# A change to a kernel

A Trainium2 kernel in raw Bass. Each change is traced through the code before it is run; then its result is given, and at the end why.

## The inputs

From the reference program:

~~~python
D_MODEL = 1024
BATCH = 1
SEQ = 256
DEPTH = 1
DEC_BATCH = 8
DEC_SEQ = 1
PAST_LEN = 2048
PAGE_SIZE = 128
HEAD_DIM = 64
N_HEADS = 8
ATTN_W = N_HEADS * HEAD_DIM
N_IDX_HEADS = 8
IDX_DIM = 64
TOPK_MAX = 256
N_MEM = 256
N_MEM_HEADS = 4
MEM_W = N_MEM_HEADS * HEAD_DIM
CONV_W = 256
CONV_K = 3
N_BRANCH = 3
N_GROUPS = 4
EXPERTS_PER_GROUP = 8
N_EXPERTS = N_GROUPS * EXPERTS_PER_GROUP
TOP_E = 2
D_EXPERT = 256
ROPE_THETA = 10000.0
ALPHA = (2.0 * DEPTH) ** 0.25
BETA = (8.0 * DEPTH) ** -0.25
QBLOCK = 32
LN_EPS = 1e-5
NEG = -1e30
SPLIT_SIZES = (CONV_W, CONV_W, CONV_W, ATTN_W, ATTN_W, ATTN_W,
               N_IDX_HEADS * IDX_DIM, IDX_DIM, N_IDX_HEADS, MEM_W, N_BRANCH * D_MODEL)
D_IN = sum(SPLIT_SIZES)
kernel_name = "hybrid_conv_dsa_mem_hiermoe_step"
~~~

The reference program's inputs, by name, type and shape:

~~~text
x_prompt: float32 [1, 256, 1024]
x_sample: float32 [8, 1, 1024]
mem_prompt: float32 [1, 256, 1024]
cache_k: float32 [1, 160, 128, 8, 64]
cache_v: float32 [1, 160, 128, 8, 64]
cache_k_idx: float32 [1, 160, 128, 64]
state_conv: float32 [1, 8, 2, 256]
cache_mem_k: float32 [1, 8, 256, 4, 64]
cache_mem_v: float32 [1, 8, 256, 4, 64]
page_table: int32 [8, 16]
w_in: float32 [1, 1024, 6216]
b_gate: float32 [1, 3072]
conv_w: float32 [1, 3, 256]
w_br_conv: float32 [1, 256, 1024]
w_br_attn: float32 [1, 512, 1024]
w_br_mem: float32 [1, 256, 1024]
w_o: float32 [1, 1024, 1024]
w_mem_k: float32 [1, 1024, 256]
w_mem_v: float32 [1, 1024, 256]
ln1_g: float32 [1, 1024]
ln1_b: float32 [1, 1024]
w_group: float32 [1, 1024, 4]
b_group: float32 [1, 4]
w_expert: float32 [1, 1024, 32]
b_expert: float32 [1, 32]
w_up: float32 [1, 32, 1024, 512]
w_down: float32 [1, 32, 256, 1024]
ln2_g: float32 [1, 1024]
ln2_b: float32 [1, 1024]
~~~

## The kernel

This version passes the check below. Parts that the changes do not touch are left out, as marked.

~~~python
from contextlib import ExitStack
import concourse.bass as bass
import numpy as np
from concourse import mybir
F32 = mybir.dt.float32
I32 = mybir.dt.int32
U32 = mybir.dt.uint32
ALU = mybir.AluOpType
ACT = mybir.ActivationFunctionType
AX = mybir.AxisListType
D = 1024
KT = D // 128
# ... lines 13 to 23 left out
NE, GRP, EPG, DE = 32, 4, 8, 256
CAP = 32
QUADS = NE // 4
# ... lines 27 to 44 left out
PAIRS = QUADS // 2
# ... lines 46 to 94 left out
def layer(nc, a, o):
# ... lines 96 to 98 left out
    with ctx:
# ... lines 100 to 275 left out
        first_s, first_ps, first_sb = sem("first_s"), sem("first_ps"), sem("first_sb")
        mask_ready, pos_ps, route_ready = sem("mask_ready"), sem("pos_ps"), sem("route_ready")
        quad_in = [sem(f"quad_in{i}") for i in range(NWS)]
        pair_s, pair_g, gat_ps, gat_sb, gt_ps, gt_sb = (sem(n) for n in (
            "pair_s", "pair_g", "gat_ps", "gat_sb", "gt_ps", "gt_sb"))
        up_th, up_h, ht2_ps, ht2_sb, y_act, y_dve, comb, pad_h = (sem(n) for n in (
            "up_th", "up_h", "ht2_ps", "ht2_sb", "y_act", "y_dve", "comb", "pad_h"))
# ... lines 283 to 328 left out
        def _(sp):
# ... lines 330 to 333 left out
            for n in range(NU1):
# ... lines 335 to 337 left out
                elif NU_GATE <= old < NU_BR:
# ... lines 339 to 352 left out
            for n in range(QUADS * WPQ):
# ... lines 354 to 367 left out
            with sp.If(most > CAP):
                with sp.Fori(0, ROUNDS - 1) as r:
                    with sp.Fori(0, QUADS) as q:
                        for u in range(WPQ):
                            sp.wait_ge(used_w, WPQ * (QUADS * r + q) + (QUADS - 1) * WPQ + u + 1)
# ... lines 373 to 384 left out
        def _(pe):
# ... lines 386 to 389 left out
            for half in range(2):
                pe.wait_ge((x_in, x2_in)[half], 16)
                for k in range(4 * half, 4 * half + 4):
# ... lines 393 to 557 left out
            def gate_tile(n, then=None, part=None):
# ... lines 559 to 561 left out
                elif n < 2:
# ... lines 563 to 711 left out
                if k % 2 == 0:
                    pe.wait_ge(unit_sem(u), UC[u])
                return slot(unit_slot(u)).rearrange("p (k n) -> p k n", k=2)[:, k % 2, :]
            def wo_first(k):
                w = wo(k)
                pe.wait_ge(m_ready, k + 1)
                for dh in range(2):
                    last = mm(bank[dh][:, :], mT[k][:, 0:128], w[:, 512 * dh:512 * dh + 512],
                              start=(k == 0), stop=(k == KT - 1))
                return last
            pe.wait_ge(att_ready, 1)
            pe.wait_ge(at_oe, 6)
            for n in range(KT):
                branch_tile(2 * KT + n)
                if n:
                    wo_first(n - 1)
            wo_first(KT - 1).then_inc(wo_ps, 1)
            for k in range(KT):
                w = wo(k)
                for j in range(4):
                    last = mm(bank[4][32 * j:32 * j + NS, 0:256], mT[k][:, 256:264], w[:, 256 * j:256 * j + 256],
                              start=(k == 0), stop=(k == KT - 1))
            last.then_inc(wo_ps, 1)
            def wo_second(dh, k0, k1):
                for k in range(k0, k1):
                    last = mm(bank[2 + dh][:, :], mT[k][:, 128:256], wo(k)[:, 512 * dh:512 * dh + 512],
                              start=(k == 0), stop=(k == KT - 1))
                return last
            def r_turn(t, half):
                for k in range(4 * half, 4 * half + 4):
                    last = tr(bank[5 + half][:, 128 * (k % 4):128 * (k % 4) + 128], h3[:, t, 128 * k:128 * k + 128])
                last.then_inc(ht_ps, 1)
            def logits(t, out, k0=0, k1=KT):
                m = 128 if t < 2 else NS
                for k in range(k0, k1):
                    last = mm(out[0:m, :], hT[:, k, 128 * t:128 * t + m], wr[:, k, :], start=(k == 0), stop=(k == KT - 1))
                return last
            pe.wait_ge(r_ready, 1)
            r_turn(0, 0)
            r_turn(0, 1)
            wo_second(0, 0, KT).then_inc(wo_ps, 1)
            pe.wait_ge(r_ready, 2)
            for k in range(KT):
                last = tr(bank[7][:, 8 * k:8 * k + 8], h3[0:NS, 2, 128 * k:128 * k + 128], NS)
            last.then_inc(ht_ps, 1)
            pe.wait_ge(c_ready, 1)
            mm(bank[1][:, 0:72], ones[:, 0:128], wsum, start=True, stop=True).then_inc(c_ps, 1)
            pe.wait_ge(ht_sb, 3)
            logits(0, bank[0][:, 0:36])
            logits(2, bank[0][:, 72:108]).then_inc(lg_ps, 1)
            wo_second(1, 0, 4)
            pe.wait_ge(r_ready, 3)
            r_turn(1, 0)
            wo_second(1, 4, KT).then_inc(wo_ps, 1)
            pe.wait_ge(r_ready, 4)
            r_turn(1, 1)
            pe.wait_ge(ht_sb, 4)
            logits(1, bank[7][:, 128:164], 0, 4)
            pe.wait_ge(ht_sb, 5)
            logits(1, bank[7][:, 128:164], 4, KT).then_inc(lg_ps, 1)
            pe.wait_ge(mask_ready, 1)
            mask = rt[:, 0:96]
            mm(bank[1][:, 0:96], c("tri"), mask, start=True, stop=False)
            mm(bank[1][:, 32:96], ones[:, 0:128], mask[:, 0:64], start=False, stop=False)
            mm(bank[1][:, 64:96], ones[:, 0:128], mask[:, 0:32], start=False, stop=True).then_inc(pos_ps, 1)
            for t in range(3):
                last = mm(bank[0][:, 0:32], ones[:, 0:128], mask[:, 32 * t:32 * t + 32], start=(t == 0), stop=(t == 2))
            last.then_inc(cnt2_ps, 1)
            def first_gather(q, i):
                if i == 0:
                    pe.wait_ge(first_s, q + 1)
                if q == 0 and i == 0:
# ... lines 784 to 803 stand in the diff
                    for kk in range(2):
                        k = 4 * half + 2 * i + kk
                        for t in range(3):
                            last = mm(bank[6 + i][:, PC * kk:PC * kk + PC], h3[:, t, k::KT],
                                      Ssl[:, t, :], start=(t == 0), stop=(t == 2))
                    last.then_inc(gat_ps, 1)
            def up_unit(q, u):
                n = WPQ * q + u
                w4 = wslot[n % NWS].rearrange("p (j r n) -> p j r n", j=4, r=2)
                pe.wait_ge(quad_in[n % NWS], 16 * (n // NWS) + 16)
                for r in range(2):
                    k = 2 * u + r
                    for j in range(4):
                        s0 = 4 * CAP * (q % 2) + CAP * j
                        last = mm(bank[5][32 * j:32 * j + 32, :], xTe[q // 2 % 2][:, k, s0:s0 + CAP], w4[:, j, r, :],
                                  start=(k == 0), stop=(k == KT - 1))
# ... lines 820 to 828 stand in the diff
            def gate_turn(q):
                pe.wait_ge(pair_g, q // 2 + 1)
                for t in range(3):
                    m = 128 if t < 2 else NS
                    last = tr(bank[7][:, 128 * t:128 * t + m],
                              SG[0:m, t, 4 * CAP * (q % 2):4 * CAP * (q % 2) + 4 * CAP], m)
                last.then_inc(gt_ps, 1)
            def mid_turn(q):
                pe.wait_ge(up_h, q + 1)
                for f in range(2):
                    last = tr(bank[5][:, 128 * f:128 * f + 128], hmid[:, f::2])
                last.then_inc(ht2_ps, 1)
            def combine(q):
                pe.wait_ge(y_act, q + 1)
                pe.wait_ge(y_dve, q + 1)
                pe.wait_ge(gt_sb, q + 1)
                g_ = GT[q % 2]
                end = q == QUADS - 1
                for t in range(2):
                    for dh in range(2):
                        last = mm(bank[2 * t + dh][:, :], g_[:, 128 * t:128 * t + 128], Ysb[:, 512 * dh:512 * dh + 512],
                                  start=False, stop=end)
                    if end:
                        last.then_inc(comb, 1)
                for j in range(4):
                    last = mm(bank[4][32 * j:32 * j + 32, 0:256], g_[:, 256:288], Ysb[:, 256 * j:256 * j + 256],
                              start=False, stop=end)
                last.then_inc(more_c if end else comb, 1)
            def residual_in():
                pe.wait_ge(aid_ready, 1)
                for t in range(2):
                    for dh in range(2):
                        mm(bank[2 * t + dh][:, :], alpha_id, h3[:, t, 512 * dh:512 * dh + 512], start=True, stop=False)
                for j in range(4):
                    mm(bank[4][32 * j:32 * j + 32, 0:256], alpha_id[:, 0:32], h3[:, 2, 256 * j:256 * j + 256],
                       start=True, stop=False)
# ... lines 865 to 871 stand in the diff
                    pe.wait_ge(quad_in[n % NWS], 16 * (n // NWS) + 16)
                    for dh in range(2):
                        for j in range(4):
                            last = mm(bank[6 + dh][32 * j:32 * j + 32, :], hT2[:, f, 32 * j:32 * j + 32],
                                      w4[:, j, dh, :], start=(f == 0), stop=(f == 1))
                    last.then_inc(used_w, 1)
            first_gather(0, 0)
            first_gather(0, 1)
            for u in range(UPS):
                pe.wait_ge(first_sb, u + 1)
# ... lines 882 to 903 stand in the diff
                pe.wait_ge(more_s, it + 1)
                for t in range(3):
                    m = 128 if t < 2 else NS
                    tr(bank[5][:, 128 * t:128 * t + m], SG[0:m, t, 0:128], m)
                for k in range(KT):
                    for t in range(3):
                        last = mm(bank[6 + k // 4][:, 128 * (k % 4):128 * (k % 4) + 128], h3[:, t, k::KT],
                                  Ssl[:, t, 0:128], start=(t == 0), stop=(t == 2))
                last.then_inc(more_gx, 1)
                pe.wait_ge(more_xe, it + 1)
                for u in range(UPS):
                    w4 = wslot[RING6[u]].rearrange("p (j r n) -> p j r n", j=4, r=2)
                    pe.wait_ge(quad_in[RING6[u]], 16 * (QUADS * WPQ // NWS) + 16 * it + 16)
                    for r in range(2):
                        k = 2 * u + r
                        for j in range(4):
                            last = mm(bank[5][32 * j:32 * j + 32, :], xTe[0][:, k, 32 * j:32 * j + 32], w4[:, j, r, :],
                                      start=(k == 0), stop=(k == KT - 1))
                    last.then_inc(used_w, 1)
                pe.wait_ge(more_h, it + 1)
                for f in range(2):
                    last = tr(bank[5][:, 128 * f:128 * f + 128], hmid[:, f::2])
                last.then_inc(more_ht, 1)
                pe.wait_ge(more_hts, it + 1)
                for f in range(2):
                    w4 = wslot[RING6[UPS + f]].rearrange("p (j d n) -> p j d n", j=4, d=2)
                    pe.wait_ge(quad_in[RING6[UPS + f]], 16 * (QUADS * WPQ // NWS) + 16 * it + 16)
                    for dh in range(2):
                        for j in range(4):
                            last = mm(bank[6 + dh][32 * j:32 * j + 32, :], hT2[:, f, 32 * j:32 * j + 32],
                                      w4[:, j, dh, :], start=(f == 0), stop=(f == 1))
                    last.then_inc(used_w, 1)
                pe.wait_ge(more_y, it + 1)
                pe.wait_ge(more_add, it + 1)
                for t in range(2):
                    for dh in range(2):
                        mm(bank[2 * t + dh][:, :], GT[0][:, 128 * t:128 * t + 128], Ysb[:, 512 * dh:512 * dh + 512],
                           start=True, stop=True)
                for j in range(4):
                    last = mm(bank[4][32 * j:32 * j + 32, 0:256], GT[0][:, 256:288], Ysb[:, 256 * j:256 * j + 256],
                              start=True, stop=True)
                last.then_inc(more_c, 1)
            pe.wait_ge(route_ready, 1)
            most = pe.value_load(cnt_u[0:1, 0:1], min_val=0, max_val=SEQ + NS)
            with pe.If(most > CAP):
                with pe.Fori(0, ROUNDS - 1) as r:
                    with pe.Fori(0, QUADS) as q:
                        more(QUADS * r + q)
                pe.wait_ge(more_add, QUADS * (ROUNDS - 1) + 1)
                for t in range(2):
                    for dh in range(2):
                        mm(bank[2 * t + dh][:, :], ident, y3[:, t, 512 * dh:512 * dh + 512], start=True, stop=True)
                mm(bank[4][:, 0:256], ident, ys, start=True, stop=True).then_inc(back_ps, 1)
            pe.wait_ge(q_ready, 1)
            mm(bank[5][:, 0:2], fourth, stats[:, 48:50], start=True, stop=True).then_inc(q_ps, 1)
        @block.scalar
        def _(act):
            act.dma_start(ident, a["consts"][:, 0:128]).then_inc(id_in, 16)
            act.wait_ge(x2_in, 16)
            act.dma_start(cst[:, 128:nconst], a["consts"][:, 128:nconst]).then_inc(cst_in, 16)
            for p in (1, 3):
                act.wait_ge(xt_ps, p + 1)
                act.activation(xT[:, 2 * p:2 * p + 2, 0:256],
                               bank[XBANK[p]][:, :].rearrange("p (k n) -> p k n", k=2), ACT.Copy).then_inc(xt_sa, 1)
            act.wait_ge(unit_sem(1), UC[1])
            act.dma_start(state[0:NS, :], a["state_conv"][0].rearrange("b r n -> b (r n)")).then_inc(small_in, 16)
            act.dma_start(brow[0:24, :], a["b_gate"][0].rearrange("(c p) -> c p", p=128)).then_inc(small_in, 16)
            for i in range(2):
                act.dma_start(lnrow[8 * i:8 * i + 8, :], a[("ln1_g", "ln1_b")[i]][0].rearrange("(k p) -> k p", p=128))\
                    .then_inc(small_in, 16)
            with nc.allow_non_contiguous_dma(reason="six columns"):
                for cc in range(2):
# ... lines 976 to 1035 left out
            act.wait_ge(o_conv, 48)
            def exps(n):
                act.wait_ge(at_m, n + 1)
                st = 8 * (n % 3)
                for t in range(2):
                    s = P1[n % 3][:, 256 * t:256 * t + 256]
                    act.activation(s, s, ACT.Exp, bias=stats[:, st + t:st + t + 1],
                                   accum_out=stats[:, st + 2 + t:st + 3 + t]).then_inc(at_e, 1)
            exps(0)
            exps(1)
            for n in range(NMH + H):
                act.wait_ge(at_t, n + 1)
                if n >= 2:
                    act.wait_ge(at_v, n - 1)
                act.activation(P2[n % 2], bank[2 + n % 2][:, :], ACT.Copy).then_inc(at_pt, 1)
                if n == 0:
                    gate_out(11)
                for g in HEAD_TILES[n]:
                    gate_out(g)
                if n + 2 < NMH + H:
                    exps(n + 2)
            sample_exp(1, H, 17)
            act.wait_ge(sa_p, SA_VALUES)
            act.dma_start(xres[:, 0:2, :], a["x_prompt"][0].rearrange("(t p) n -> p t n", p=128)).then_inc(xres_in, 16)
            act.dma_start(xres[0:NS, 2, :], a["x_sample"].rearrange("b t n -> (b t) n")).then_inc(xres_in, 16)
            act.dma_start(lng, a["ln1_g"].broadcast_to([128, D])).then_inc(ln_in, 16)
            act.dma_start(lnb, a["ln1_b"].broadcast_to([128, D])).then_inc(ln_in, 16)
            act.dma_start(wr[:, :, 0:4], a["w_group"][0].rearrange("(k p) n -> p k n", p=128)).then_inc(ln_in, 16)
            act.dma_start(wr[:, :, 4:36], a["w_expert"][0].rearrange("(k p) n -> p k n", p=128)).then_inc(ln_in, 16)
            act.dma_start(rb[:, 0:4], a["b_group"].broadcast_to([128, 4])).then_inc(ln_in, 16)
            act.dma_start(rb[:, 4:36], a["b_expert"].broadcast_to([128, 32])).then_inc(ln_in, 16)
            act.wait_ge(xres_in, 32)
            act.activation(xres[:, 0:2, :], xres[:, 0:2, :], ACT.Copy, scale=ALPHA).then_inc(xr_ready, 1)
            act.activation(xres[0:NS, 2, :], xres[0:NS, 2, :], ACT.Copy, scale=ALPHA).then_inc(xr_ready, 1)
            def std(i, t):
                act.wait_ge(var_ready, i)
                m = 128 if t < 2 else NS
                act.activation(stats[0:m, 40 + t:41 + t], stats[0:m, 36 + t:37 + t], ACT.Sqrt).then_inc(std_ready, 1)
            def h_turned(i, t):
                for half in range(2):
                    act.wait_ge(ht_ps, i + half)
                    act.activation(hT[:, 4 * half:4 * half + 4, 128 * t:128 * t + 128],
                                   bank[5 + half][:, :].rearrange("p (k n) -> p k n", k=4), ACT.Copy).then_inc(ht_sb, 1)
            std(1, 0)
            h_turned(1, 0)
            std(2, 2)
            act.wait_ge(ht_ps, 3)
            act.activation(hT[:, :, 256:264], bank[7][:, 0:64].rearrange("p (k n) -> p k n", k=KT),
                           ACT.Copy).then_inc(ht_sb, 1)
            h_turned(4, 1)
            std(3, 1)
            act.wait_ge(e_ready, 1)
            act.activation(rt[:, 96:132], rt[:, 96:132], ACT.Exp).then_inc(exp_ready, 1)
            act.wait_ge(wo_ps, 4)
            act.dma_start(ln2g, a["ln2_g"].broadcast_to([128, D])).then_inc(ln2_in, 16)
            act.dma_start(ln2b, a["ln2_b"].broadcast_to([128, D])).then_inc(ln2_in, 16)
            for j in range(4):
                for name, dst in (("ln2_g", g4), ("ln2_b", b4)):
                    act.dma_start(dst[32 * j:32 * j + 32, :], a[name][:, 256 * j:256 * j + 256].broadcast_to([32, 256]))\
                        .then_inc(ln2_in, 16)
            def gathered(pair, half):
                for i in range(2):
                    act.wait_ge(gat_ps, 4 * (pair - 1) + 2 * half + i + 1)
                    k = 4 * half + 2 * i
                    act.activation(xTe[pair % 2][:, k:k + 2, :].rearrange("p k n -> p (k n)"), bank[6 + i][:, :],
                                   ACT.Copy).then_inc(gat_sb, 1)
            def first_gathered(q, i):
                act.wait_ge(first_ps, 4 * q + i + 1)
                act.activation(xTe[0][:, 2 * i:2 * i + 2, 128 * q:128 * q + 128],
                               bank[6 + i % 2][:, 0:256].rearrange("p (k n) -> p k n", k=2), ACT.Copy).then_inc(first_sb, 1)
            for i in range(4):
                first_gathered(0, i)
# ... lines 1108 to 1122 stand in the diff
                act.wait_ge(more_gx, it + 1)
                for i in range(2):
                    act.activation(xTe[0][:, 4 * i:4 * i + 4, 0:128], bank[6 + i][:, :].rearrange("p (k n) -> p k n", k=4),
                                   ACT.Copy)
                act.activation(GT[0][:, 0:264], bank[5][:, 0:264], ACT.Copy).then_inc(more_xe, 1)
                act.wait_ge(used_w, WPQ * QUADS + WPQ * it + UPS)
                act.activation(th, bank[5][:, 0:256], ACT.Tanh, scale=0.5).then_inc(more_th, 1)
                act.wait_ge(more_ht, it + 1)
                act.activation(hT2.rearrange("p f n -> p (f n)"), bank[5][:, 0:256], ACT.Copy).then_inc(more_hts, 1)
                act.wait_ge(used_w, WPQ * QUADS + WPQ * it + WPQ)
                act.activation(Ysb[:, 0:512], bank[6][:, :], ACT.Copy)
                act.activation(Ysb[:, 512:1024], bank[7][:, :], ACT.Copy).then_inc(more_y, 1)
            act.wait_ge(route_ready, 1)
            most = act.value_load(cnt_u[0:1, 0:1], min_val=0, max_val=SEQ + NS)
            with act.If(most > CAP):
                with act.Fori(0, ROUNDS - 1) as r:
                    with act.Fori(0, QUADS) as q:
                        more(QUADS * r + q)
            for t in range(3):
                act.wait_ge(var_ready, 4 + t)
                act.activation(stats[:, 40 + t:41 + t], stats[:, 36 + t:37 + t], ACT.Sqrt).then_inc(std_ready, 1)
        @block.gpsimd
        def _(pool):
            pool.dma_start(page_sb[:, :], a["page_table"].rearrange("b (g o) -> (b g) o", o=1)).then_inc(page_in, 16)
            pool.wait_ge(page_in, 16)
            pool.wait_ge(unit_sem(1), UC[1])
            pool.indirect_dma_start(kidx.rearrange("p j d -> p (j d)"), None,
                                    a["cache_k_idx"][0].rearrange("g j d -> g (j d)"),
                                    bass.IndirectOffsetOnAxis(ap=page_sb[:, 0:1], axis=0)).then_inc(kidx_in, 16)
            def tiles(dst):
                return dst.rearrange("(t p) n -> p t n", p=128)
            pool.wait_ge(proj_free, 2)
            pool.dma_start(tiles(o["kidx_prompt"]), proj[:, 0:2, KI0:KI0 + HD]).then_inc(o_v, 16)
            pool.dma_start(o["kidx_sample"], proj[0:NS, 2, KI0:KI0 + HD]).then_inc(o_v, 16)
            pool.wait_ge(proj_free, 4)
            pool.dma_start(tiles(o["k_prompt"]), proj[:, 0:2, K0:K0 + AW]).then_inc(o_v, 16)
            pool.dma_start(o["k_sample"], proj[0:NS, 2, K0:K0 + AW]).then_inc(o_v, 16)
            pool.wait_ge(proj_free, 5)
            pool.dma_start(tiles(o["v_prompt"]), proj[:, 0:2, V0:V0 + AW]).then_inc(o_v, 16)
            pool.dma_start(o["v_sample"], proj[0:NS, 2, V0:V0 + AW]).then_inc(o_v, 16)
            pool.wait_ge(proj_free, 7)
            pool.dma_start(o["conv_prompt"], proj[126:128, 1, U0:U0 + 256]).then_inc(o_conv, 16)
            pool.dma_start(o["conv_sample"][:, 1, :], proj[0:NS, 2, U0:U0 + 256]).then_inc(o_conv, 16)
            pool.dma_start(o["conv_sample"][:, 0, :], a["state_conv"][0][:, 1, :]).then_inc(o_conv, 16)
            pool.wait_ge(tr_ps, NTA)
            pool.wait_ge(qr_ps, 1)
            pool.memset(knew, 0.0).then_inc(new_zero, 1)
            pool.memset(vnew, 0.0).then_inc(new_zero, 1)
            pool.wait_ge(new_zero, 2)
            pool.dma_start(knew[0:128:16, :], proj[0:NS, 2, K0:K0 + AW]).then_inc(knew_in, 16)
            pool.dma_start(vnew[0:128:16, :], proj[0:NS, 2, V0:V0 + AW]).then_inc(knew_in, 16)
            pool.wait_ge(proj_free, MEMC + 1)
            pool.dma_start(tiles(o["memk_prompt"]), mk_tok).then_inc(o_mem, 16)
            pool.dma_start(tiles(o["memv_prompt"]), mv_tok).then_inc(o_mem, 16)
            pool.wait_ge(idx_ready, 1)
            ck = a["cache_k"][0].rearrange("g j h d -> (g j) (h d)")
            cv = a["cache_v"][0].rearrange("g j h d -> (g j) (h d)")
            for i in range(16):
                pool.indirect_dma_start(Kg[:, i, :], None, ck,
                                        bass.IndirectOffsetOnAxis(ap=idx_sb[:, i:i + 1], axis=0)).then_inc(kg_in, 16)
            pool.wait_ge(sa_p, 4)
            for i in range(16):
                pool.indirect_dma_start(Vg[:, i, :], None, cv,
                                        bass.IndirectOffsetOnAxis(ap=idx_sb[:, i:i + 1], axis=0)).then_inc(vg_in, 16)
            pool.wait_ge(m_ready, KT)
            pool.memset(h3[:, 2, :], 0.0).then_inc(pad_h, 1)
            pool.wait_ge(o_v, 16 * 6)
            pool.wait_ge(o_conv, 48)
            pool.wait_ge(o_mem, 32)
        @block.vector
        def _(dve):
            V = nc.vector
# ... lines 1195 to 1236 left out
            def evacuate(i):
# ... lines 1238 to 1252 left out
                elif col == KI0:
# ... lines 1254 to 1260 left out
                elif col == CC0:
# ... lines 1262 to 1428 left out
            for k in range(KT):
# ... lines 1430 to 1433 left out
                elif k == 1:
                    conv_tap(0, 2)
                    conv_gate(0)
                elif k == 2:
                    sample_spread(0, NMH)
                elif k == 3:
                    conv_start(1)
                    conv_tap(1, 1)
                elif k == 4:
                    sample_shift(0, NMH, 16)
                elif k == 5:
                    sample_sum(0, NMH, 16)
                elif k == 6:
# ... lines 1447 to 1452 left out
            for k in range(8):
# ... lines 1454 to 1456 left out
                elif k == 2:
                    conv_samples(0)
                elif k == 3:
                    sample_place(0, NMH, memoT, dchain)
                elif k == 4:
# ... lines 1462 to 1680 left out
            ln_centre(h3, 1, lng, ytmp)
            ln_rstd(1, 3)
            dve.wait_ge(lg_ps, 2)
            logit(1, bank[7][:, 128:164])
            mask = rt[:, 0:96].rearrange("p (t g e) -> p t g e", t=3, g=GRP)
            eg = rt[:, 96:108].rearrange("p (t n) -> p t n", t=3)
            e8 = rt[:, 108:132].rearrange("p (t n) -> p t n", t=3)
            m3, m1, w3 = rt[:, 132:135], rt[:, 136:139], rt[:, 140:143]
            oh4 = rt[:, 144:156].rearrange("p (t n) -> p t n", t=3)
            les = rt[:, 156:180].rearrange("p (t n) -> p t n", t=3)
            pick = rt[:, 180:204].rearrange("p (t n) -> p t n", t=3)
            rank = rt[:, 204:228].rearrange("p (t n) -> p t n", t=3)
            t12 = rt[:, 228:240].rearrange("p (t n) -> p t n", t=3)
            tge = rt[:, 240:336].rearrange("p (t e g) -> p t e g", t=3, g=GRP)
            more8, same8 = (wsp[:, 192 * i:192 * i + 192].rearrange("p (t i j) -> p t i j", t=3, i=8) for i in range(2))
            def b3(x, n):
                return x.unsqueeze(2).broadcast_to([128, 3, n])
            lgg = lg[:, :, 0:4]
            link(V.tensor_reduce(m3, lgg, AX.X, ALU.max))
            tt(t12, lgg, b3(m3, 4), ALU.is_equal)
            tt(t12, t12, c("rank4").unsqueeze(1).broadcast_to([128, 3, 4]), ALU.mult)
            link(V.tensor_reduce(w3, t12, AX.X, ALU.max))
            tt(oh4, t12, b3(w3, 4), ALU.is_equal)
            tt(tge, lg[:, :, 4:36].rearrange("p t (g e) -> p t e g", g=GRP),
               oh4.unsqueeze(2).broadcast_to([128, 3, 8, 4]), ALU.mult)
            link(V.tensor_reduce(les, tge, AX.X, ALU.add))
            other8 = les.unsqueeze(2).broadcast_to([128, 3, 8, 8])
            this8 = les.unsqueeze(3).broadcast_to([128, 3, 8, 8])
            V.tensor_tensor(more8, other8, this8, ALU.is_gt)
            tt(same8, other8, this8, ALU.is_equal)
            tt(same8, same8, c("tri8").rearrange("p (i j) -> p i j", i=8).unsqueeze(1).broadcast_to([128, 3, 8, 8]),
               ALU.mult)
            tt(more8, more8, same8, ALU.add)
            link(V.tensor_reduce(rank, more8, AX.X, ALU.add))
            tt(pick, rank, b3(c("most2"), 8), ALU.is_lt)
            tt(mask, pick.unsqueeze(2).broadcast_to([128, 3, GRP, 8]), oh4.unsqueeze(3).broadcast_to([128, 3, GRP, 8]),
               ALU.mult, mask_ready)
            tt(eg, lgg, b3(m3, 4), ALU.subtract)
            link(V.tensor_reduce(m1, les, AX.X, ALU.max))
            tt(e8, les, b3(m1, 8), ALU.subtract, e_ready)
            ln_scale(h3, 1, 3, lnb, ytmp, h_ready)
            dve.wait_ge(pos_ps, 1)
            link(V.scalar_tensor_tensor(posm.rearrange("p t n -> p (t n)"), bank[1][:, 0:96], 1.0, rt[:, 0:96],
                                        ALU.add, ALU.mult))
            s8 = Ssl.rearrange("p t (e s) -> p t e s", e=8)
            g8 = SG.rearrange("p t (e s) -> p t e s", e=8)
            io8 = c("iota")[:, 1:CAP + 1].unsqueeze(1).broadcast_to([128, 8, CAP])
            for q in range(2):
                link(V.tensor_tensor(s8[:, :, 4 * q:4 * q + 4, :],
                                     posm[:, :, 4 * q:4 * q + 4].unsqueeze(3).broadcast_to([128, 3, 4, CAP]),
                                     io8[:, 0:4, :].unsqueeze(1).broadcast_to([128, 3, 4, CAP]), ALU.is_equal), first_s)
            dve.wait_ge(exp_ready, 1)
            link(V.tensor_reduce(w3, eg, AX.X, ALU.add))
            tt(e8, e8, pick, ALU.mult)
            link(V.tensor_reduce(m1, e8, AX.X, ALU.add))
            ts(m1, m1, 0.5, None, ALU.max)
            tt(w3, w3, m1, ALU.mult)
            link(V.reciprocal(w3, w3))
            tt(e8, e8, b3(w3, 8), ALU.mult)
            tt(gatew.rearrange("p t (g e) -> p t g e", g=GRP), e8.unsqueeze(2).broadcast_to([128, 3, GRP, 8]),
               oh4.unsqueeze(3).broadcast_to([128, 3, GRP, 8]), ALU.mult)
            def slots_of(pair):
                pos8 = posm[:, :, 8 * pair:8 * pair + 8]
                for t in range(3):
                    link(V.tensor_tensor(s8[:, t], pos8[:, t].unsqueeze(2).broadcast_to([128, 8, CAP]), io8,
                                         ALU.is_equal), pair_s if t == 2 else dchain)
            def gates_of(pair):
                gat8 = gatew[:, :, 8 * pair:8 * pair + 8]
                for t in range(3):
                    link(V.tensor_tensor(g8[:, t], gat8[:, t].unsqueeze(2).broadcast_to([128, 8, CAP]), s8[:, t],
                                         ALU.mult), pair_g if t == 2 else dchain)
            gates_of(0)
            dve.wait_ge(cnt2_ps, 1)
            link(V.tensor_reduce(m1[:, 0:1], bank[0][:, 0:32], AX.X, ALU.max))
            link(V.tensor_copy(cnt_u[:, :], m1[:, 0:1]), route_ready)
            dve.wait_ge(first_ps, 8)
            slots_of(1)
            for i in range(2):
                link(V.memset(GT[i][:, 264:288], 0.0))
            ts(alpha_id, ident, ALPHA)
            link(V.tensor_reduce(fourth[:, 0:32], ident.rearrange("p (j i) -> p i j", j=4), AX.X, ALU.add))
            for j in range(1, 4):
                ts(fourth[:, 32 * j:32 * j + 32], fourth[:, 0:32], 0.25)
            ts(fourth[:, 0:32], fourth[:, 0:32], 0.25, s=aid_ready)
            for q in range(QUADS):
                dve.wait_ge(up_th, q + 1)
                link(V.scalar_tensor_tensor(hm, th, 1.0, bank[5][:, 0:256], ALU.add, ALU.mult))
                link(V.scalar_tensor_tensor(hmid, hm, 0.5, bank[5][:, 256:512], ALU.mult, ALU.mult), up_h)
                if q % 2 == 1 and q + 1 < QUADS:
                    p = (q + 1) // 2
                    dve.wait_ge(gt_ps, 2 * p)
                    gates_of(p)
                    if p + 1 < PAIRS:
                        dve.wait_ge(gat_ps, 4 * p)
                        slots_of(p + 1)
                dve.wait_ge(used_w, WPQ * (q + 1))
                link(V.tensor_copy(Ysb[:, 512:1024], bank[7][:, :]), y_dve)
            def more(it, e0, round_):
                dve.wait_ge(rnd, round_)
                pos4 = posm[:, :, bass.ds(e0, 4)]
                gat4 = gatew[:, :, bass.ds(e0, 4)]
                s4 = Ssl[:, :, 0:128].rearrange("p t (j s) -> p t j s", j=4)
                g4 = SG[:, :, 0:128].rearrange("p t (j s) -> p t j s", j=4)
                io_ = c("iota")[:, 1:CAP + 1].unsqueeze(1).broadcast_to([128, 4, CAP])
                for t in range(3):
                    V.tensor_tensor(s4[:, t], pos4[:, t].unsqueeze(2).broadcast_to([128, 4, CAP]), io_, ALU.is_equal)\
                        .then_inc(dloop, 1)
                dve.wait_ge(dloop, 5 * it + 3)
                for t in range(3):
                    V.tensor_tensor(g4[:, t], gat4[:, t].unsqueeze(2).broadcast_to([128, 4, CAP]), s4[:, t], ALU.mult)\
                        .then_inc(more_s if t == 2 else dloop, 1)
                dve.wait_ge(more_th, it + 1)
                V.scalar_tensor_tensor(hm, th, 1.0, bank[5][:, 0:256], ALU.add, ALU.mult).then_inc(dmid, 1)
                dve.wait_ge(dmid, it + 1)
                V.scalar_tensor_tensor(hmid, hm, 0.5, bank[5][:, 256:512], ALU.mult, ALU.mult).then_inc(more_h, 1)
                dve.wait_ge(more_c, it + 2)
                for t in range(2):
                    for dh in range(2):
                        y_ = y3[:, t, 512 * dh:512 * dh + 512]
                        V.tensor_tensor(y_, y_, bank[2 * t + dh][:, :], ALU.add)
                V.tensor_tensor(ys, ys, bank[4][:, 0:256], ALU.add).then_inc(more_add, 1)
            dve.wait_ge(ln2_in, 16 * 10)
            most = dve.value_load(cnt_u[0:1, 0:1], min_val=0, max_val=SEQ + NS)
            with dve.If(most > CAP):
                dve.wait_ge(more_c, 1)
                for t in range(2):
                    for dh in range(2):
                        V.tensor_copy(y3[:, t, 512 * dh:512 * dh + 512], bank[2 * t + dh][:, :])
                V.tensor_copy(ys, bank[4][:, 0:256]).then_inc(more_add, 1)
                with dve.Fori(0, ROUNDS - 1) as r:
                    dve.wait_ge(more_add, QUADS * r + 1)
                    V.tensor_scalar(posm, posm, float(-CAP), None, ALU.add).then_inc(rnd, 1)
                    with dve.Fori(0, QUADS) as q:
                        more(QUADS * r + q, 4 * q, r + 1)
                dve.wait_ge(back_ps, 1)
            def y_stats(t):
                dve.wait_ge(comb, QUADS + t)
                for dh in range(2):
                    link(V.bn_stats(stats[:, 6 * dh:6 * dh + 6], bank[2 * t + dh][:, :]))
                link(V.bn_aggr(stats[:, 44 + 2 * t:46 + 2 * t], stats[:, 0:12]))
                ts(stats[:, 36 + t:37 + t], stats[:, 45 + 2 * t:46 + 2 * t], EPS, None, ALU.add, s=var_ready)
            def y_centre(t):
                for dh in range(2):
                    cs = slice(512 * dh, 512 * dh + 512)
                    link(V.scalar_tensor_tensor(y3[:, t, cs], bank[2 * t + dh][:, :], stats[:, 44 + 2 * t:45 + 2 * t],
                                                ln2g[:, cs], ALU.subtract, ALU.mult))
            def y_rstd(t, turn_):
                dve.wait_ge(std_ready, turn_)
                link(V.reciprocal(stats[:, 40 + t:41 + t], stats[:, 40 + t:41 + t]))
            def y_scale(t):
                for dh in range(2):
                    cs = slice(512 * dh, 512 * dh + 512)
                    link(V.scalar_tensor_tensor(y3[:, t, cs], y3[:, t, cs], stats[:, 40 + t:41 + t], ln2b[:, cs],
                                                ALU.mult, ALU.add), y_ready)
            y_stats(0)
            y_stats(1)
            dve.wait_ge(more_c, 1)
            link(V.bn_stats(stats[:, 24:30], bank[4][:, 0:256]))
            mean4, mq4 = stats[:, 48:49], stats[:, 49:50]
            link(V.bn_aggr(stats[:, 48:50], stats[:, 24:30]))
            link(V.scalar_tensor_tensor(mq4, mean4, mean4, mq4, ALU.mult, ALU.add), q_ready)
            y_centre(0)
# ... lines 1843 to 1876 left out
~~~

## The check

Each version is built for the chip and then run in the instruction-level simulator with its race detector on. The run must end, and the outputs must be finite and agree with the reference within bounds. A version can fail by a data race, a semaphore race, a deadlock, NaN or inf, wrong values, a read of memory that it has not written, or a refusal by the build. The simulator fills memory that was never written with NaN and refuses most reads of bytes that still belong to an earlier tile.

## Change 1, to the kernel above

~~~diff
--- before.py
+++ after.py
@@ -784,20 +784,21 @@
                     pe.wait_ge(h_ready, 3)
                 if 4 * q + i >= 2:
                     pe.wait_ge(first_sb, 4 * q + i - 1)
+                if q == 1 and i == 1:
+                    pe.wait_ge(gt_sb, 1)
                 for kk in range(2):
                     k = 2 * i + kk
                     for t in range(3):
                         last = mm(bank[6 + i % 2][:, 128 * kk:128 * kk + 128], h3[:, t, k::KT],
                                   Ssl[:, t, 128 * q:128 * q + 128], start=(t == 0), stop=(t == 2))
                 last.then_inc(first_ps, 1)
-            def gather(pair, half):
+            def gather(pair, half, q):
                 pe.wait_ge(pair_s, pair)
                 for i in range(2):
                     n = 4 * (pair - 1) + 2 * half + i
                     if n >= 2:
                         pe.wait_ge(gat_sb, n - 1)
-                    q = 2 * (pair - 1) + half
-                    if i == 0 and q:
+                    if i == 0:
                         pe.wait_ge(y_act, q)
                     if i == 1:
                         pe.wait_ge(gt_sb, q + 1)
@@ -820,9 +821,7 @@
                 last.then_inc(used_w, 1)
             def up(q):
                 pe.wait_ge(ht2_sb, q)
-                if q == 1:
-                    pe.wait_ge(first_sb, 8)
-                else:
+                if q > 1:
                     pe.wait_ge(gat_sb, 4 * (q // 2))
                 for u in range(UPS):
                     up_unit(q, u)
@@ -865,7 +864,10 @@
             def down(q):
                 pe.wait_ge(ht2_sb, q + 1)
                 pe.wait_ge(gt_sb, q + 1)
-                pe.wait_ge(gat_sb, min(4 * (PAIRS - 1), 2 * (q + 1)))
+                if q == 0:
+                    pe.wait_ge(first_sb, 8)
+                else:
+                    pe.wait_ge(gat_sb, min(4 * (PAIRS - 1), 2 * (q + 1)))
                 for f in range(2):
                     n = WPQ * q + UPS + f
                     w4 = wslot[n % NWS].rearrange("p (j d n) -> p j d n", j=4, d=2)
@@ -882,22 +884,30 @@
                 up_unit(0, u)
                 if u < 2:
                     first_gather(0, u + 2)
-            for i in range(4):
-                first_gather(1, i)
-            for q in range(QUADS):
-                if q:
-                    up(q)
-                    pe.wait_ge(y_dve, q)
-                else:
-                    pe.wait_ge(first_sb, 8)
+            gate_turn(0)
+            first_gather(1, 0)
+            first_gather(1, 1)
+            mid_turn(0)
+            first_gather(1, 2)
+            first_gather(1, 3)
+            down(0)
+            up(1)
+            pe.wait_ge(y_dve, 1)
+            gate_turn(1)
+            gather(1, 0, 1)
+            mid_turn(1)
+            residual_in()
+            combine(0)
+            gather(1, 1, 1)
+            down(1)
+            for q in range(2, QUADS):
+                up(q)
+                pe.wait_ge(y_dve, q)
                 gate_turn(q)
                 if q + 2 < QUADS:
-                    gather(q // 2 + 1, q % 2)
+                    gather(q // 2 + 1, q % 2, q)
                 mid_turn(q)
-                if q:
-                    combine(q - 1)
-                else:
-                    residual_in()
+                combine(q - 1)
                 down(q)
             combine(QUADS - 1)
             def more(it):
@@ -1108,15 +1118,20 @@
             for q in range(QUADS):
                 act.wait_ge(used_w, WPQ * q + UPS)
                 act.activation(th, bank[5][:, 0:256], ACT.Tanh, scale=0.5).then_inc(up_th, 1)
-                if q == 0:
-                    for i in range(4):
-                        first_gathered(1, i)
                 act.wait_ge(gt_ps, q + 1)
                 act.activation(GT[q % 2][:, 0:264], bank[7][:, 0:264], ACT.Copy).then_inc(gt_sb, 1)
-                if q + 2 < QUADS:
-                    gathered(q // 2 + 1, q % 2)
+                if q == 0:
+                    first_gathered(1, 0)
+                    first_gathered(1, 1)
+                elif q + 2 < QUADS or q == 1:
+                    gathered(q // 2 + 1 if q > 1 else 1, q % 2 if q > 1 else 0)
                 act.wait_ge(ht2_ps, q + 1)
                 act.activation(hT2.rearrange("p f n -> p (f n)"), bank[5][:, 0:256], ACT.Copy).then_inc(ht2_sb, 1)
+                if q == 0:
+                    first_gathered(1, 2)
+                    first_gathered(1, 3)
+                elif q == 1:
+                    gathered(1, 1)
                 act.wait_ge(used_w, WPQ * (q + 1))
                 act.activation(Ysb[:, 0:512], bank[6][:, :], ACT.Copy).then_inc(y_act, 1)
             def more(it):
~~~

### Trace

**Step 1. Hunks in order.**
- `first_gather`: adds `if q == 1 and i == 1: pe.wait_ge(gt_sb, 1)`. Touches bank 7 and semaphore `gt_sb`.
- `gather`: takes `q` as a parameter, and its `y_act` wait is now unconditional for i == 0. Touches banks 6 and 7.
- `up`: the `first_sb, 8` wait for q == 1 is dropped, and the `gat_sb` wait remains for q > 1. Touches bank 5 and `xTe`.
- `down`: for q == 0 it waits `first_sb, 8`, otherwise the `gat_sb` wait as before. Touches banks 6 and 7.
- PE main order: q = 0 and q = 1 are unrolled. `gate_turn(0)` moves before the second quad's first gathers, and `mid_turn(0)` sits between `first_gather(1, 1)` and `first_gather(1, 2)`. `residual_in` and `combine(0)` move into q = 1, and both halves of pair 1 are gathered in q = 1.
- ACT loop: `first_gathered(1, 0..3)` is split two and two around the `hT2` copy. Pair 1's `gathered` halves are both in q = 1.
- No hunk touches the vector block.

**Step 2. Constants.** QUADS = 8 and PAIRS = 4. `up_unit` uses k = 2u + r up to KT - 1 = 7, so UPS = 4. `down` adds two units, so WPQ = 6.

**Step 3. PE up to `gate_turn(0)`.** `first_gather(0, 0..3)` raises `first_ps` to 4. Each `up_unit(0, u)` follows `pe.wait_ge(first_sb, u + 1)`, so `first_sb` is 4 at u = 3 and `used_w` reaches 4. `gate_turn(0)` then overwrites bank 7. Could ACT still be reading that bank? The last reader is `first_gathered(0, 3)`, whose increment makes `first_sb` 4, and PE has already waited for it. The turn also needs `pair_g` at 1. On the vector queue `gates_of(0)` comes after `exp_ready` and before any wait on `first_ps`, so it arrives. `gt_ps` becomes 1.

**Step 4. `first_gather(1, 0)` and `(1, 1)`.** For (1, 0) the waits are `first_s` 2 and `first_sb` 4 + 0 - 1 = 3. Bank 6 was last read by `first_gathered(0, 2)`, which is increment 3, so the write is ordered. For (1, 1) the waits are `first_sb` 4 and `gt_sb` 1. ACT reaches `gt_sb` 1 after `used_w` 4, the tanh, and `gt_ps` 1, none of which needs a later PE instruction. Bank 7 is therefore free, and the new wait covers the gate turn's reader. After these two, `first_ps` is 6.

**Step 5. ACT at q = 0.** After `gt_sb` 1 it runs `first_gathered(1, 0)`, needing `first_ps` 4 + 0 + 1 = 5, and `first_gathered(1, 1)`, needing 6. Both are met, so `first_sb` is 6. It next stands at `act.wait_ge(ht2_ps, q + 1)`, that is 1, which comes from `mid_turn(0)`.

**Step 6. PE at `mid_turn(0)`.** Its first line is `pe.wait_ge(up_h, q + 1)`, value 1. Who raises `up_h`? The printed increment is the second `scalar_tensor_tensor` in the vector loop `for q in range(QUADS)`, writing `hmid`. The later `more` body uses `more_h`. So does the vector engine reach trip 0 of that loop with only what PE has issued?

The vector lines in order are:
- `gates_of(0)`
- `dve.wait_ge(cnt2_ps, 1)`, met by the count matmuls placed before `first_gather`
- the `route_ready` copy
- `dve.wait_ge(first_ps, 8)`
- `slots_of(1)`
- the memsets, `alpha_id`, `fourth`
- the q loop

The wait for 8 stands before the loop. It protects `Ssl`, which `slots_of(1)` rewrites and which every first gather reads.

Each `first_gather` call increments `first_ps` once, at `last.then_inc(first_ps, 1)`. Before `mid_turn(0)` there are four calls for q = 0 and two for q = 1, giving 6. The missing two are `first_gather(1, 2)` and `first_gather(1, 3)`, placed after `mid_turn(0)` on the same PE queue. In the old order all four q = 1 calls preceded `gate_turn(0)` and `mid_turn(0)`, so the count was 8 by then.

**Step 7. Can anything break the ring?** The PE waits for `up_h` 1, the vector engine waits for `first_ps` 8, and `first_ps` 7 and 8 lie behind the PE's own wait. The PE page's reorder window pulls only LDWEIGHTS ahead, while matmuls stay in program order. The wait itself stops the queue, so the later gathers cannot pass it. ACT waits for `ht2_ps` 1 and offers nothing to either. The vector block is not in the diff and its lines are printed, so the threshold is still 8. The stall does not depend on timing or data.

**Step 8. Is there an earlier race?** ACT's writes of `xTe[0]` for q = 1 go to columns 128:256, while `up_unit(0, ...)` reads 0:128, so they are disjoint. The ACT copy to `GT[0]` covers 0:264, and the vector memset covers 264:288 and sits behind the blocked wait anyway. The tanh reads bank 5 after `used_w` 4, and no PE write to bank 5 is issued before the stall. Nothing unordered shows up.

**Step 9. Remaining places, supposing the stall were absent.**
- `down(0)` waits for `first_sb` 8, so banks 6 and 7 are drained and `xTe[0]` is complete for `up(1)`. That carries the wait removed from `up`.
- `gather(1, 0, 1)` waits for `y_act` 1 before bank 6. Bank 7 is covered by `pe.wait_ge(y_dve, 1)` and then by `gt_sb` 2.
- `gather(1, 1, 1)` has n = 2 and 3 and waits for `gat_sb` 1 and 2, which frees each bank.
- At vector q = 1, `gates_of(1)` needs `gt_ps` 2 and `slots_of(2)` needs `gat_ps` 4. Both come before `down(1)`, and `up_h` 2 is raised before them, so there is no second ring.
- ACT's order at q = 1 is `gathered(1, 0)`, the `hT2` copy, then `gathered(1, 1)`, which matches PE. `down(1)` waits for min(12, 4) = 4, which is met.
- At q = 2, `gather(2, 0, 2)` has n = 4, waiting for `gat_sb` 3 and `y_act` 2. At q = 7 there is no gather and `combine(6)` runs as before.

**Step 10. Weighing.** One fault stands, and it is certain on every schedule. PE at `mid_turn(0)` waits on `up_h` 1, while the vector engine at `dve.wait_ge(first_ps, 8)` can see only 6. It is met in the first quad, before any output of this phase, and no race precedes it. The forecast is that the run stops in a deadlock.

Verdict before the run: it deadlocks (chance of passing: 2 in 100).

### Result

The version deadlocked.

~~~text
DeadlockException: Deadlock detected!
simulate(): machine quiescent with 63 timeline(s) still parked — deadlock:
  core 0 I-143: parked on SemWait { wait: SyncWait { sync_type: semaphore, id: 209, ant_name: Some("used_w"), wait_mode: sem_ge_imm, wait_value: Some(5), wait_reg: None }, receive_overhead_ns: 0 }
  core 0 I-2001: parked on SemWait { wait: SyncWait { sync_type: semaphore, id: 202, ant_name: Some("up_h"), wait_mode: sem_ge_imm, wait_value: Some(1), wait_reg: None }, receive_overhead_ns: 29 }
  core 0 I-3180: parked on SemWait { wait: SyncWait { sync_type: semaphore, id: 203, ant_name: Some("ht2_ps"), wait_mode: sem_ge_imm, wait_value: Some(1), wait_reg: None }, receive_overhead_ns: 8 }
[cut]
~~~

## Trying a fix

Step 6 holds: I-2001 is `mid_turn(0)` parked on `up_h` 1, and I-3180 is ACT on `ht2_ps` 1 behind it; the vector line is cut. Only `slots_of(1)` needs `first_ps` 8, so it moves behind the first `up_h`, keeping the interleaving.

~~~diff
--- before.py
+++ after.py
@@ -1769,6 +1769,5 @@
             link(V.tensor_reduce(m1[:, 0:1], bank[0][:, 0:32], AX.X, ALU.max))
             link(V.tensor_copy(cnt_u[:, :], m1[:, 0:1]), route_ready)
-            dve.wait_ge(first_ps, 8)
-            slots_of(1)
+            dve.wait_ge(first_ps, 6)
             for i in range(2):
                 link(V.memset(GT[i][:, 264:288], 0.0))
@@ -1782,4 +1781,7 @@
                 link(V.scalar_tensor_tensor(hm, th, 1.0, bank[5][:, 0:256], ALU.add, ALU.mult))
                 link(V.scalar_tensor_tensor(hmid, hm, 0.5, bank[5][:, 256:512], ALU.mult, ALU.mult), up_h)
+                if q == 0:
+                    dve.wait_ge(first_ps, 8)
+                    slots_of(1)
                 if q % 2 == 1 and q + 1 < QUADS:
                     p = (q + 1) // 2
~~~

Six first gathers precede `mid_turn(0)`, so the vector engine reaches `up_h` 1; the last two follow, and `Ssl` is rewritten only after `first_ps` 8. `pair_s` 1 still precedes `gather(1, 0, 1)`, which waits for it. The wait for 6 keeps the memsets behind `up_unit(0, ...)`. The remaining risk is a fault in the second quad that the stall hid, or an alias in left-out lines; the recounted waits make both unlikely. Chance of passing: 91 in 100.

The patched version passed the check.

The run confirms that the new order ends with correct values in the simulator; the patched version was not run on a chip. The patch cures the fault and keeps the whole change. `dve.wait_ge(first_ps, 6)` holds more order than the printed lines ask for; whether an alias in the left-out lines needs it cannot be read here. It gives up rewriting `Ssl` before the vector loop. Moving `mid_turn(0)` behind `first_gather(1, 3)` is another place to mend, not run.

## Why change 1 failed

The deciding rule comes from the code: a wait must not stand, on its own queue, ahead of an increment that another queue needs before it can supply that wait. Before the change, all four `first_gather(1, i)` came ahead of `mid_turn(0)` on PE. A chip would hang too (not run), since the wait is unsatisfiable there as well; the Trainium skill's page "Debugging Trainium Hangs" names unsatisfiable semaphore waits as a cause.

The trace in hindsight. Step 6 decided it, by the count of `first_ps` and the place of the two missing increments; step 7 showed that they cannot pass PE's own wait. Step 1 is wrong in a detail that decides nothing: `combine(0)` already ran at q = 1, through `combine(q - 1)`, and of the two only `residual_in()` moved there. Step 2 inferred UPS and WPQ, whose definitions are not printed; the parked wait on `used_w` 5 fits a count stopped at 4. Step 9 found no second ring in the rest of the new order, and the patched version, which keeps that PE and ACT order, supports this in the simulator.

To carry over. When instructions that raise a semaphore are moved behind another wait on their queue, recount that semaphore at the wait and check every threshold on the other queues, changed or not, that stands before the increment being awaited.
